# A change to a kernel

A Trainium2 kernel in Tile. Each change is traced through the code before it is run; then its result is given, and at the end why.

## The inputs

From the reference program:

~~~python
D_MODEL = 1024
BATCH = 1
SEQ = 512
DEPTH = 4
DEC_BATCH = 1
DEC_SEQ = 32
PAST_LEN = 256
CHUNK = 64
Q_BLOCK = 128
N_MIXERS = 3
N_A_LAYERS = (DEPTH + 2) // 3
N_B_LAYERS = (DEPTH + 1) // 3
N_C_LAYERS = DEPTH // 3
ROPE_THETA = 500000.0
EPS = 1e-6
D_SUB = 64
H_A = D_MODEL // (2 * D_SUB)
ROT_A = D_SUB // 4
H_B = 4
DQK_B = D_MODEL // (2 * H_B)
DV_B = D_MODEL // H_B
FORGET_BIAS = 3.0
H_C = 8
NOPE_C = 128
ROPE_C = 64
V_C = 128
Q_LORA = 384
KV_LORA = 256
D_FF = -(-8 * D_MODEL // (3 * 256)) * 256
kernel_name = 'hybrid_streaming_encoder_step'
~~~

The reference program's inputs, by name, type and shape:

~~~text
x_prompt: float32 [1, 512, 1024]
x_sample: float32 [1, 32, 1024]
c_prompt: float32 [1, 1024]
c_sample: float32 [1, 1024]
cache_a_k: float32 [2, 1, 256, 8, 128]
cache_a_v: float32 [2, 1, 256, 8, 128]
state_b_c: float32 [1, 1, 4, 128, 256]
state_b_n: float32 [1, 1, 4, 128]
state_b_m: float32 [1, 1, 4]
cache_c_kv: float32 [1, 1, 256, 256]
cache_c_kr: float32 [1, 1, 256, 64]
w_ada: float32 [4, 1024, 6144]
b_ada: float32 [4, 6144]
g_norm1: float32 [4, 1024]
g_norm2: float32 [4, 1024]
w_a_qkv: float32 [2, 1024, 3072]
a_lambda: float32 [2, 4, 64]
g_a_sub: float32 [2, 128]
w_a_o: float32 [2, 1024, 1024]
w_b_in: float32 [1, 1024, 3080]
b_b_gates: float32 [1, 8]
g_b_out: float32 [1, 1024]
w_b_out: float32 [1, 1024, 1024]
w_c_dq: float32 [1, 1024, 384]
g_c_q: float32 [1, 384]
w_c_uq: float32 [1, 384, 1536]
w_c_dkv: float32 [1, 1024, 320]
g_c_kv: float32 [1, 256]
w_c_ukv: float32 [1, 256, 2048]
w_c_o: float32 [1, 1024, 1024]
w_ffn_in: float32 [4, 1024, 5632]
w_ffn_out: float32 [4, 2816, 1024]
g_final: float32 [1024]
~~~

## The kernel

This version passes the check below. Parts that the changes do not touch are left out, as marked.

~~~python
import math
from contextlib import ExitStack, contextmanager
import concourse.bass as bass
import concourse.tile as tile
from concourse import mybir
from concourse._compat import with_exitstack
F32 = mybir.dt.float32
F32R = mybir.dt.float32r
AF = mybir.ActivationFunctionType
ALU = mybir.AluOpType
AX = mybir.AxisListType
PSUM = bass.MemoryType.PSUM
P = 128
D = 1024
KT = D // P
# ... lines 16 to 18 left out
T = SEQ + DEC
DEPTH = 4
NH = 8
# ... lines 22 to 29 left out
NEVER = float("inf")
EXP_LN, SILU = "natural_log_exp_and_others", "silu_and_others"
SPLITS = 5
NBH = 8
PACE = 1.0
MOVES = 2
RAWS = 6
LAG = 0.13
TO_PE = 0.13
BACK = 1.0
# ... lines 40 to 47 stand in the diff
        self.t = 0.0
        self.tasks = []
        self.n = 0
        self.wrote, self.read, self.busy, self.rings, self.prev = {}, {}, {}, {}, {}
        self.behind, self.first = {}, {}
        self.log, self.floor, self.idle = [], {}, []
        self.start, self.back = 0.0, BACK
    def spawn(self, prio, gen):
        self.n += 1
        self.tasks.append([prio, self.n, None, gen])
    def run(self):
        while self.tasks:
            self.fill()
            at = [(0.0 if k[2] is None else k[2](), k[0], k[1], k) for k in self.tasks]
            self.t = max(self.t, min(a[0] for a in at))
            assert self.t < NEVER, "no task can go on"
            k = min((a for a in at if a[0] <= self.t), key=lambda a: a[1:3])[3]
# ... lines 65 to 69 left out
    def later(self, gen):
        self.idle.append([gen, next(gen)])
    def fill(self, all_of_it=False):
        for k in list(self.idle):
            while k[1] is not None:
# ... lines 75 to 81 left out
            if k[1] is None:
                self.idle.remove(k)
    def note_down(self, t, issue):
        self.n += 1
        self.log.append((t, self.n, issue))
    def flush(self):
        self.log.sort(key=lambda a: a[:2])
        for _, _, issue in self.log:
            issue()
        self.log = []
        for eng, rows in self.busy.items():
            self.floor[eng] = max([self.floor.get(eng, 0.0)] + [b for _, b in rows])
    @contextmanager
    def not_before(self, done):
        keep, self.start = self.start, done
        yield
        self.start = keep
# ... lines 99 to 104 left out
    def spans(ap):
        row = ap.ap[0][0]
        p0, lo = divmod(ap.offset, row) if row else (0, ap.offset)
# ... lines 108 to 110 left out
        while len(dims) > 1 and len(los) * dims[0][1] <= 16:
            st, n = dims.pop(0)
            los = [a + i * st for a in los for i in range(n)]
        size = 1 + sum((n - 1) * st for st, n in dims)
# ... lines 115 to 117 left out
    def latest(table, ap):
        name, spans = Sched.spans(ap)
        t = 0.0
        for p0, p1, lo, hi, at in table.get(name, ()):
            if at > t and any(p0 < d and c < p1 and lo < b and a < hi for c, d, a, b in spans):
                t = at
        return t
    @staticmethod
    def note(table, ap, t):
        name, spans = Sched.spans(ap)
        rows = table.setdefault(name, [])
        for p0, p1, lo, hi in spans:
            rows[:] = [r for r in rows if not (p0 <= r[0] and r[1] <= p1 and lo <= r[2] and r[3] <= hi and r[4] <= t)]
            rows.append((p0, p1, lo, hi, t))
    def ring(self, key, bufs, name):
# ... lines 133 to 135 left out
        names.append(name)
# ... lines 137 to 140 left out
    def let_go(self, name):
        return max((r[4] for t in (self.wrote, self.read) for r in t.get(name, ())), default=0.0)
    def free(self, key, bufs):
        names = self.rings.get(key, [])
        return self.let_go(names[-bufs]) + TO_PE if len(names) >= bufs else 0.0
    def ready(self, *aps):
        return max(self.latest(self.wrote, a) for a in aps) + TO_PE
    def writable(self, ap):
        name = ap.tensor.name
        t = self.let_go(self.prev[name]) if name in self.prev else 0.0
        if name in self.behind and name not in self.first:
            if self.behind[name] not in self.first: print("ORDER", name, self.behind[name])
            t = max(t, self.first.get(self.behind[name], 0.0) + 1e-4)
        return max(t, self.latest(self.read, ap))
    def hole(self, eng, t, cost, take=True):
# ... lines 156 to 163 left out
        rows.append((t, t + cost))
        rows.sort()
        old = self.t - 150.0
        while rows and rows[0][1] < old:
            self.floor[eng] = max(self.floor.get(eng, 0.0), rows.pop(0)[1])
# ... lines 169 to 174 left out
    def begin(self, outs, t):
        for o in outs:
            self.first.setdefault(o.tensor.name, t)
    def done(self, outs, ins, read, wrote):
        for a in [*outs, *ins]:
            if getattr(self, "next", {}).get(a.tensor.name) in self.first:
                print("LATE", a.tensor.name, self.next[a.tensor.name], self.t)
        for a in ins:
            self.note(self.read, a, read)
        for o in outs:
            self.note(self.wrote, o, wrote)
# ... lines 186 to 191 left out
    def dma(self, eng, outs, ins, size, issue):
# ... lines 193 to 199 left out
        at = self.hole("DMA", t + ahead, max(size / 359e3, 0.06))
        if eng == "SP":
            t = at - ahead
        self.begin(outs, t)
        end = at + size / 359e3
# ... lines 205 to 207 left out
def on_chip(ap):
    return hasattr(ap, "offset") and not ap.tensor.name.startswith(("in_", "out_"))
class Engine:
    def __init__(self, eng, kind, sched):
        self.eng, self.kind, self.sched = eng, kind, sched
    def cost(self, name, args, kw, outs, ins):
# ... lines 214 to 219 left out
        if self.kind == "ACT":
            c = (0.05 if psum else 0.094) + n / 1200.0
            if name == "activation":
                if hasattr(kw.get("bias"), "offset") or hasattr(kw.get("scale"), "offset"):
# ... lines 224 to 232 left out
        c += 0.062 * sum(hasattr(kw.get(k), "offset") for k in ("scalar", "scalar1", "scalar2"))
        fast = name in ("tensor_scalar", "tensor_copy") and not psum and outs[0].dtype == F32
        return c + n / (1920.0 if fast else 960.0)
    def __getattr__(self, name):
        f = getattr(self.eng, name)
        def call(*args, **kw):
# ... lines 239 to 241 left out
            aps = [a for a in args if hasattr(a, "offset")]
            outs = aps[:1] + [v for k, v in kw.items() if k in ("out", "accum_out")]
            ins = aps[1:] + [v for k, v in kw.items() if k not in ("out", "accum_out") and hasattr(v, "offset")]
# ... lines 245 to 253 left out
class Tensor:
    def __init__(self, pe, sched):
        self.pe, self.sched = pe, sched
    def _held(self, out, lhs, rhs, passes, issue, turn=False):
# ... lines 258 to 270 left out
        at = max(s.t, s.ready(lhs, rhs), s.writable(out) + TO_PE)
        s.t = at + cost
        s.begin((out,), at)
        s.done((out,), (lhs, rhs), s.t + 0.2, s.t + 0.2)
        s.note_down(at, issue)
# ... lines 276 to 281 left out
def tile_trunk(ctx: ExitStack, tc: tile.TileContext, I, O):
    nc = tc.nc
    sched = Sched()
    V, S_, G = Engine(nc.vector, "DVE", sched), Engine(nc.scalar, "ACT", sched), Engine(nc.gpsimd, "POOL", sched)
    SP = Engine(nc.sync, "SP", sched)
    PE = Tensor(nc.tensor, sched)
    E = mybir.EngineType
    ctx.enter_context(tc.manual_schedule(engines={E.PE, E.DVE, E.Activation, E.Pool, E.SP}))
    at = -(-nc.sbuf_base // 32) * 32
    nc.alloc_sbuf_tensor("slots", [P, RAWS * D], F32)
    raws, los = (
        [nc.alloc_sbuf_tensor_at(f"{n}_{i}", [P, D], dt, offset=at + 4 * D * i).ap() for i in range(RAWS)]
# ... lines 294 to 299 stand in the diff
    pB = ctx.enter_context(tc.tile_pool(name="pB", bufs=1, space=PSUM))
    pO = ctx.enter_context(tc.tile_pool(name="pO", bufs=1, space=PSUM))
    uid = [0]
    def nm(s):
        uid[0] += 1
        return f"{s}_{uid[0]}"
    def ringed(t, pool, tag, bufs):
        sched.ring((id(pool), tag), bufs, t.tensor.name)
        return t
    class Banks:
        def __init__(self, n):
            self.last, self.shut = [None] * n, [True] * n
        def at(self, i):
            name = self.last[i]
            if name is None:
                return 0.0
            return sched.let_go(name) + TO_PE if self.shut[i] and name in sched.first else NEVER
        def free(self):
            return min(self.at(i) for i in range(len(self.last)))
        def get(self, kind):
            i = min(range(len(self.last)), key=self.at)
            assert self.at(i) < NEVER, "no bank"
            t = ringed(pB.tile([P, 512], F32, tag=f"b{i}", name=nm(kind)), pB, f"b{i}", 1)
            self.last[i], self.shut[i] = t.tensor.name, kind == "T"
            return t
        def done(self, *tiles):
            for t in tiles:
                if t.tensor.name in self.last:
                    self.shut[self.last.index(t.tensor.name)] = True
# ... lines 329 to 343 left out
    def t_need(*aps):
        return lambda: max(banks.free(), sched.ready(*aps))
    def need(*aps):
        return lambda: sched.ready(*aps)
# ... lines 348 to 351 left out
        def get():
            return ringed(pool.tile([P, *shape], F32, tag="S", name=nm("S")), pool, "S", bufs)
        get.free = lambda: sched.free((id(pool), "S"), bufs)
        return get
    def sb(pool, shape, tag, dt=F32, bufs=None):
        kw = {} if bufs is None else {"bufs": bufs}
        return ringed(pool.tile(list(shape), dt, tag=tag, name=nm(tag), **kw), pool, tag, bufs or 1)
    def const(name, shape):
        t = base.tile(list(shape), F32, name=f"c_{name}")
        SP.dma_start(out=t, in_=I[name])
# ... lines 362 to 364 left out
    def mul(out, a, b):
        V.tensor_tensor(out=out, in0=a, in1=b, op=ALU.mult)
    def add(out, a, b):
        V.tensor_tensor(out=out, in0=a, in1=b, op=ALU.add)
    def stt(out, a, s, b, op0, op1):
        return V.scalar_tensor_tensor(out=out, in0=a, scalar=s, in1=b, op0=op0, op1=op1)
    def act(out, x, f, bias=None, scale=None, accum=None):
        kw = {}
        if bias is not None:
            kw["bias"] = bias
        if scale is not None:
            kw["scale"] = scale
        if accum is not None:
            kw["accum_out"] = accum
        return S_.activation(out, x, f, **kw)
# ... lines 380 to 384 left out
    SP.dma_start(out=cT, in_=I["cT"])
    ident = base.tile([P, P], F32, name="ident")
    bada = base.tile([P, DEPTH, 48], F32, name="bada")
# ... lines 388 to 390 left out
    def base_constants():
        for t, n in ((ident, "ident"), (bada, "b_adaT"), (g1, "g1T"), (g2, "g2T"), (gfin, "gfT")):
            SP.dma_start(out=t, in_=I[n])
# ... lines 394 to 398 left out
    V.memset(ones_d, 1.0 / D)
# ... lines 400 to 404 left out
    def tables(name, after):
        with sched.not_before(after):
            S_.preload_act_table_set(name)
    tables(EXP_LN, last_silu)
    class Lock:
# ... lines 410 to 416 left out
        def drop(self):
            self.held = False
    def all_weights():
        stage, i = 0, 0
        for w in ordered_weights():
            if isinstance(w, int):
                stage, i = w, 0
                continue
            yield (w, G) if not isinstance(w, tuple) and (stage, i) in ON_POOL else w
            i += 1
    def ordered_weights():
# ... lines 428 to 440 stand in the diff
                yield I["w_bg"]
                for h in range(HB):
                    for z in range(6):
                        yield I["w_bh"][h, z]
                yield 10 * l + 1
                yield from (I["w_bo"][g, p] for g in range(2) for p in range(4))
            else:
                yield from (I["w_cdkv"][0], I["w_cdkv"][1], I["w_ckr"], (I["permC"], None), (I["ckvT"], None), *(I["w_cdq"][z] for z in range(3)))
                for h in range(NH):
                    yield I["w_ch"][h]
                    if h % 2 == 0:
                        yield I["w_cqr"][h // 2]
                yield 10 * l + 1
                yield from (I["w_co"][g, p] for g in range(2) for p in range(4))
            for bi in range(2):
                yield 10 * l + 2 + 2 * bi
                for t in range(11 * bi, 11 * bi + 11):
                    yield from (I["w_fin"][l, t, z] for z in range(2))
                yield 10 * l + 3 + 2 * bi
                for j in range(0, KT, 2):
                    yield from (I["w_fo"][l, bi, j], I["w_fl"][l, bi, j // 2], I["w_fo"][l, bi, j + 1])
# ... lines 462 to 473 stand in the diff
                self.before.append(last.get(i))
# ... lines 475 to 484 stand in the diff
                self.raws.append((raws[k], False))
                self.tiles.append((sb(wp, raws[k].shape, "wh", F32R, bufs=SPLITS), los[k], k))
                self.his.append(k)
            self.taken = n
            return self.tiles[:]
        def more(self, n=SPLITS):
            end = min(len(self.aps), self.taken + n)
            while True:
                k = len(self.tiles)
                if k < len(self.raws):
                    raw, eng = self.raws[k]
                    if eng is None:
                        self.tiles.append((raw, None, k))
                        continue
                    if len(self.his) < SPLITS or self.his[-SPLITS] in self.used:
                        hi = sb(wp, raw.shape, "wh", F32R, bufs=SPLITS)
                        lo = los[self.slot[k]][: raw.shape[0], : raw.shape[1]]
                        with sched.any_time():
                            split(hi, lo, raw, eng)
                        self.tiles.append((hi, lo, k))
                        self.his.append(k)
                        continue
                k = len(self.raws)
                if k >= end or not self.free(k):
                    break
# ... lines 510 to 516 stand in the diff
            self.taken += 1
            self.more(0)
            assert len(self.tiles) >= self.taken, "a weight that is held too long"
            w = self.tiles[self.taken - 1]
            self.more(more)
            return w
        def drop(self, *ws):
            self.used.update(w[2] for w in ws)
            self.more()
    feed = Feed(all_weights())
# ... lines 527 to 532 left out
    def units(us, started=False):
        n = len(us[0][1])
        for k in range(n):
            for ps, parts in us:
# ... lines 537 to 542 left out
                yield (lambda ps=ps, xx=xx: max(sched.writable(ps), sched.ready(*xx))) if k == 0 else need(*xx)
                prod(ps, w, xx, start=(k == 0), stop=(k == n - 1))
    pending = set()
    def hparts(w, a, b):
        return [(wk(w, k), (hh[:, k, a:b], hl[:, k, a:b]), lambda k=k: NEVER if (k, a) in pending else 0.0) for k in range(KT)]
    def h_units(ws, i, pss):
        a, b = HALVES[i]
        yield from units([(ps[:, : b - a], hparts(w, a, b)) for w, ps in zip(ws, pss)])
    mods = {}
    def mod_tile(l):
        mods[l] = sb(base, [P, 48, 2], "mod", bufs=2)
    def ada_rows(ps, raw, first=0):
# ... lines 555 to 572 stand in the diff
            SP.dma_start(out=raw, in_=I["w_adaT"][l, t])
            for s in range(2):
                yield "DVE", (raw,), 1.21
                V.tensor_tensor_reduce(
                    out=junk if s == 0 else raw,
                    in0=raw,
                    in1=sc[:, s],
                    scale=1.0,
                    scalar=bada[:, l, t : t + 1],
                    op0=ALU.mult,
                    op1=ALU.add,
                    accum_out=mods[l][:, t, s : s + 1],
                )
    def scale_of(l, which):
# ... lines 587 to 589 left out
        stt(a, mods[l][:, o : o + 8, :], 1.0, g[:, l, :, None].to_broadcast([P, KT, 2]), ALU.add, ALU.mult)
        return a
    class Norm:
        def __init__(self):
            self.ss = sb(nrm, [P, T], "ss", bufs=1)
            self.rs = sb(nrm, [P, T], "rs", bufs=1)
            self.last = {}
        def add(self, j, a, b, eng=None, whole=False, square=False):
            sq = sb(nrm, [P, 288], "sq", bufs=2)[:, : b - a] if j else self.ss[:, a:b]
# ... lines 599 to 604 left out
            if j == KT - 1 and not whole:
                self.last[a] = sq
            else:
                eng = eng or (G if j < KT - 2 else V)
                eng.tensor_tensor(out=self.ss[:, a:b], in0=self.ss[:, a:b], in1=sq[:, : b - a], op=ALU.add)
        def rstd(self, a, b):
            ps = t_bank()
            PE.matmul(ps[:, : b - a], ones_d, self.ss[:, a:b], start=True, stop=False)
            PE.matmul(ps[:, : b - a], ones_d, self.last[a][:, : b - a], start=False, stop=True)
            act(self.rs[:, a:b], ps[:, : b - a], AF.Ln, bias=eps)
            return act(self.rs[:, a:b], self.rs[:, a:b], AF.Exp, scale=-0.5)
        def half(self, i, am, sh, silu=False):
# ... lines 617 to 621 left out
            if b == T:
                bc = [P, KT, DEC]
                t = sb(nrm, bc, "hs", bufs=1)
                G.tensor_tensor(out=t, in0=x[:, :, c:b], in1=am[:, :, 1:2].to_broadcast(bc), op=ALU.mult)
                G.tensor_tensor(out=t, in0=t, in1=self.rs[:, None, c:b].to_broadcast(bc), op=ALU.mult)
                G.tensor_tensor(out=t, in0=t, in1=sh[:, :, 1:2].to_broadcast(bc), op=ALU.add)
                S_.copy(hh[:, :, c:b], t)
                G.tensor_tensor(out=hl[:, :, c:b], in0=t, in1=hh[:, :, c:b].bitcast(F32), op=ALU.subtract)
            for j in range(KT):
                at = self.column(j, a, c, 0, am, sh)
                pending.discard((j, a))
                yield lambda: at - PACE
        def column(self, j, a, b, side, am, sh):
            t = sb(nrm, [P, 256], "ht", bufs=4)[:, : b - a]
            at = stt(t, x[:, j, a:b], am[:, j, side : side + 1], self.rs[:, a:b], ALU.mult, ALU.mult)
            act(hh[:, j, a:b], t, AF.Identity, bias=sh[:, j, side : side + 1])
            stt(hl[:, j, a:b], t, sh[:, j, side : side + 1], hh[:, j, a:b], ALU.add, ALU.subtract)
            return at
    def residual(j, half, ps, gt):
        a, b = HALVES[half]
        c = min(b, SEQ)
        r = stt(x[:, j, a:c], ps[:, : c - a], gt[:, j, 0:1], x[:, j, a:c], ALU.mult, ALU.add)
        if b == T:
            r = stt(x[:, j, c:b], ps[:, c - a : b - a], gt[:, j, 1:2], x[:, j, c:b], ALU.mult, ALU.add)
# ... lines 646 to 649 left out
        def get(self):
            i, self.i = self.i % (5 + self.n), self.i + 1
            if i < 4:
                return (yield from mm_bank())
            if i == 4:
                return (yield from o_wait())
            yield self.sbank.free
            return self.sbank()
    def final_norm_task(norm, i, finish):
        a, b = HALVES[i]
        yield t_need(norm.ss[:, a:b], norm.last[a][:, : b - a])
        yield from finish(norm, i)
    def out_block(load, drop, parts, gt, get, order, norm=None, finish=None, gate=None):
        ws = {}
        final = {j: k for k, (j, _) in enumerate(order)}
        for k, (j, i) in enumerate(order):
            if gate is not None:
                yield gate[i]
            if j not in ws:
                ws[j] = load(j)
# ... lines 670 to 674 left out
            if final[j] == k:
                drop(j, ws.pop(j))
            if norm is not None:
                norm.add(j, a, b)
                if j == KT - 1:
                    pending.update((k, a) for k in range(KT))
                    sched.spawn(0, final_norm_task(norm, i, finish))
# ... lines 682 to 684 left out
    def paired():
        cache = {}
        def load(j):
            if j % 2 == 0:
                cache[j // 2] = feed.get()
            hi, lo, _ = cache[j // 2]
            o = (j % 2) * 512
            return hi[:, o : o + 512], lo[:, o : o + 512]
        def drop(j, w):
            if j % 2:
                feed.drop(cache[j // 2])
        return load, drop
    def ffn(l, finish, ada_queue):
        with ExitStack() as es:
            fp = es.enter_context(tc.tile_pool(name=f"ffn{l}", bufs=1, reuse_waits="tile"))
            gt = mods[l][:, 40:48, :]
            cyc = Cycle(s_pool(es, [512], 2))
            last = {}
            for bi, (t0, t1) in enumerate(((0, 11), (11, 22))):
# ... lines 704 to 717 left out
                while t < t1:
                    if ada_queue and bi == 0 and t == 2:
                        sc, junk = sb(fp, [P, 2, D], "sc"), sb(fp, [P, D], "junk")
                        G.dma_start(out=sc, in_=I["c_rep"])
                        act(sc, sc, AF.Silu)
                        sched.later(ada_dve(ada_queue, fp, sc, junk))
                    wide = 2 if t == 0 else 1
                    ts_ = range(t, t + wide)
                    ws = {q: [feed.get(), feed.get()] for q in ts_}
                    for i in range(2):
                        for q in ts_:
                            pss = []
                            for _ in range(2):
                                pss.append((yield from cyc.get()))
# ... lines 732 to 738 left out
                            if i == 1:
                                feed.drop(*ws[q])
# ... lines 741 to 744 left out
                def load(j):
                    w = feed.get()
                    if j % 2 == 0:
                        small[j] = small[j + 1] = feed.get()
                    return w, small[j], 3 * (j % 2)
                def drop(j, w):
                    feed.drop(w[0])
                    del small[j]
                    if j ^ 1 not in small:
                        feed.drop(w[1])
                def parts(w, a, b):
                    r = []
                    for k in range(11):
                        ww = wk(w[0], k) if k < 8 else wk(w[1], k - 8 + w[2])
                        uh, ul = u[t0 + k]
                        r.append((ww, (uh[:, a:b], ul[:, a:b])))
                    return r
                if bi == 1:
                    print("LEFT", [k[1] is not None for k in sched.idle])
                    sched.fill(True)
                if bi == 0:
                    yield from out_block(load, drop, parts, gt, cyc.get, BOTH)
                else:
                    yield from out_block(load, drop, parts, gt, cyc.get, last_by_half(2), Norm(), finish)
            sched.flush()
    def row_softmax(pool, ps, n, nk, scale, outs, masked):
# ... lines 771 to 776 left out
        V.tensor_scalar(out=mx[:, :n], in0=mx[:, :n], scalar1=-scale, scalar2=None, op0=ALU.mult)
        for s in range(n):
            act(outs[s], ps[:, s, :nk], AF.Exp, bias=mx[:, s : s + 1], scale=scale, accum=sm[:, s : s + 1])
# ... lines 780 to 783 left out
    def times_v(pool, pr, v, po):
# ... lines 785 to 795 left out
        for kt in range(4):
            yield need(*pts[kt])
            ks = slice(kt * P, (kt + 1) * P)
# ... lines 799 to 802 left out
    def sample_times_v(p, vs, lock, pt, out):
# ... lines 804 to 811 left out
        yield every(lock.free, o_free, need(pt))
        lock.take()
        po = o_bank()
        out.append(po)
        for h in range(4):
            c = slice(32 * h, 32 * h + 32)
# ... lines 818 to 820 left out
    class Progress:
        def __init__(self):
            self.at = {}
        def done(self, *key):
            self.at[key] = sched.t
        def count(self, *key):
            self.at[key] = self.at.get(key, 0) + 1
        def after(self, *keys):
            return lambda: 0.0 if all(k in self.at for k in keys) else NEVER
        def counted(self, n, *key):
            return lambda: 0.0 if self.at.get(key, 0) >= n else NEVER
# ... lines 832 to 834 left out
    def rope_task(pool, pr, key, ps, i, hi, lo, r, perm, cos, sin, bufs=2):
# ... lines 836 to 842 left out
        def rest():
# ... lines 844 to 850 left out
            add(r[:, a:b], r[:, a:b], t2)
            c = min(b, SEQ)
            split(hi[:, a:c], lo[:, a:c], r[:, a:c])
            if key is not None:
                pr.count(*key)
            if i == 1 and key is not None and key[0] in tails:
# ... lines 857 to 860 left out
    def layer_a(l, j, finish, early, first):
        lam_init = 0.8 - 0.6 * math.exp(-0.3 * l)
        with ExitStack() as es:
            ap = es.enter_context(tc.tile_pool(name=f"a{l}", bufs=1, reuse_waits="tile"))
            gt = mods[l][:, 16:24, :]
            pair = s_pool(es, [2, 512], 1)
            fetch = SP if first else G
            def at(shape, name, dt=F32):
                return ap.tile(list(shape), dt, name=f"a{l}_{name}")
            cos, sin, perm = at([P, T], "cos"), at([P, T], "sin"), at([P, P], "perm", F32R)
            gsub, nlam = at([P, 1], "gsub"), at([P, 1], "nlam")
            def constants(after=0.0):
                p = sb(ap, [P, 512], "p1", bufs=2)
                lam = p[:, :256].rearrange("p (a b) -> p a b", a=4)
                for t, src in ((cos, I["cosA"]), (sin, I["sinA"]), (gsub, I["gsubT"][j]), (lam, I["lam_rep"][j]), (p[:, 256 : 256 + P], I["permA"])):
                    fetch.dma_start(out=t, in_=src)
                S_.copy(perm, p[:, 256 : 256 + P])
                V.tensor_scalar(out=gsub, in0=gsub, scalar1=1.0 - lam_init, scalar2=None, op0=ALU.mult)
                lj, ls = at([P, 64], "lj"), at([P, 2], "ls")
                for s in range(2):
                    V.tensor_tensor_reduce(out=lj, in0=lam[:, 2 * s], in1=lam[:, 2 * s + 1], scale=1.0, scalar=0.0,
                                           op0=ALU.mult, op1=ALU.add, accum_out=ls[:, s : s + 1])
                with sched.not_before(after):
                    act(ls, ls, AF.Exp)
                V.tensor_scalar(out=nlam, in0=ls[:, 1:2], scalar1=ls[:, 0:1], scalar2=lam_init,
                                op0=ALU.subtract, op1=ALU.subtract)
            scale = 64 ** -0.5
            oT, o32, st, smp = {}, {}, {}, {}
# ... lines 889 to 895 stand in the diff
                    for g in range(2):
                        parts.append(sb(ap, [P, 512], tags[g], bufs=bufs))
                        SP.dma_start(out=parts[-1], in_=I["w_ada0"][i, :, 512 * g : 512 * g + 512])
                return parts
            def first_column(k, parts, am, norm):
                ps = mmb()
                for c in range(2):
                    for g in range(2):
                        yield need(parts[2 * c + g])
                        ada_rows(ps[:, c * P : (c + 1) * P], parts[2 * c + g], 4 * g)
                part = sb(nrm, [P, 256], "ht", bufs=4)[:, : 2 * P]
                S_.copy(part, ps[:, : 2 * P])
                yield need(part)
                for g in range(2):
                    PE.transpose(ps[:, (2 + g) * P : (3 + g) * P], part[:, g * P : (g + 1) * P], ident)
                s2 = sb(nrm, [P, 2, 2], "ada4", bufs=2)
                V.tensor_reduce(out=s2, in_=ps[:, 2 * P :].rearrange("p (c g s) -> p c s g", c=2, g=4)[:, :, 0:2, :], axis=AX.X, op=ALU.add)
                banks.done(ps)
                for t, g in ((KT + k, 0), (k, 1)):
                    V.tensor_scalar(out=mods[l][:, t, :], in0=s2[:, g], scalar1=bada[:, l, t : t + 1], scalar2=None, op0=ALU.add)
                V.tensor_scalar(out=am[:, k, :], in0=mods[l][:, KT + k, :], scalar1=1.0, scalar2=g1[:, l, k : k + 1], op0=ALU.add, op1=ALU.mult)
                sh = mods[l][:, 0:8, :]
                yield pg.after(("rs",))
# ... lines 919 to 922 left out
            def warm_up(ps):
                w = sb(ap, [P, 288], "xh", F32R, bufs=2)[:, :256]
                V.memset(w.bitcast(F32), 1.0)
                yield need(w)
                while sched.t < WARM:
                    PE.matmul(ps, w[:, :P], w, start=True, stop=True)
                    yield None
            def first_input(ws, am, norm, pss, past):
                for n in range(4):
                    SP.dma_start(out=x[:, 2 * n : 2 * n + 2], in_=I["xT"][:, 2 * n : 2 * n + 2])
                base_constants()
                quarter = [slice(256 * c, 256 * c + 256) for c in range(4)]
                def piece(c):
# ... lines 936 to 938 left out
                    SP.dma_start(out=two, in_=I["w_qkv"][0, 0, 0:2, :, cols].rearrange("z p n -> p z n"))
                    SP.dma_start(out=one_, in_=I["w_qkv"][0, 0, 2, :, cols])
                    return two[:, 0], two[:, 1], one_
                def cut(c, parts):
                    cols = quarter[c]
                    with sched.any_time():
                        for w, raw in zip(ws, parts):
                            split(w[0][:, cols], w[1][:, cols], raw, G if c else V)
                    pg.done("w", c)
                def sums():
                    for k in range(KT):
                        for i, (a, b) in enumerate(HALVES):
                            if i == 0:
                                norm.add(k, a, b, V, k == KT - 1, k < 3)
# ... lines 953 to 955 left out
                            yield need(sq)
                            PE.matmul(pss[1][0][:, : b - a], ones_d, sq, start=(k == 0), stop=(k == KT - 1))
                    a, b = HALVES[0]
                    yield need(norm.ss[:, a:b])
                    PE.matmul(pss[0][0][:, : b - a], ones_d, norm.ss[:, a:b], start=True, stop=True)
                    for i, (a, b) in enumerate(HALVES):
                        act(norm.rs[:, a:b], pss[i][0][:, : b - a], AF.Ln, bias=eps)
                        done = act(norm.rs[:, a:b], norm.rs[:, a:b], AF.Exp, scale=-0.5)
                    tables(SILU, done)
                    pg.done("rs")
                sched.spawn(0, sums())
# ... lines 967 to 969 left out
                for k in range(KT):
                    yield from first_column(k, rows.pop(k), am, norm)
# ... lines 972 to 977 left out
                for i in range(2):
                    SP.dma_start(out=sc[i], in_=I["c_rep"][:, i])
                    done = act(sc[i], sc[i], AF.Silu)
                tables(EXP_LN, done)
                constants(done + 1.3)
                feed.more()
                past()
            def project(h):
# ... lines 986 to 992 left out
                def past():
                    eng = fetch if h < 5 else G
                    eng.dma_start(out=ks[:, 0:PAST], in_=I["ckT"][j, g, :, h4])
                    eng.dma_start(out=vs[:, 0:2], in_=I["cv"][j, g, :, :, h4 * P : (h4 + 1) * P])
                if not (h == 0 and first):
# ... lines 998 to 1012 left out
                def tail_k(h):
                    S_.copy(smp[h][1][:, PAST:], st[h]["rk"][:, SEQ:])
                    G.dma_start(out=O["a_k"][j, h], in_=st[h]["rk"])
                tails["q"], tails["k"] = tail_q, tail_k
                def finish_unit(z, i, ps):
                    a, b = HALVES[i]
                    if z < 2:
                        n = "qk"[z]
                        sched.spawn(1, rope_task(ap, pg, (n, h), ps, i, *s[n], s["r" + n], perm, cos, sin))
# ... lines 1022 to 1025 left out
                    if i == 1:
                        G.dma_start(out=O["a_v"][j, h], in_=rv)
                        sched.spawn(1, turn_v())
# ... lines 1029 to 1041 left out
                if not (first and h == 0):
                    ws = [feed.get() for z in range(3)] if h == 0 else None
                else:
                    pp = pair()
                    pss = [[mmb() for _ in range(3)], [pp[:, 0, :], pp[:, 1, :], o_bank()]]
                    am = sb(base, [P, KT, 2], "amod", bufs=2)
                    norm = Norm()
                    ws = feed.first(3)
                    sched.spawn(0, first_input(ws, am, norm, pss, past))
                    sched.spawn(99, warm_up(pss[0][2][:, :256]))
                    for k in range(KT):
                        yield pg.after(("in", k), ("w", k // 2))
                        for i, (a, b) in enumerate(HALVES):
                            for w, ps in zip(ws, pss[i]):
                                w, xx, _ = hparts(w, a, b)[k]
                                yield need(*w, *xx)
                                prod(ps[:, : b - a], w, xx, start=(k == 0), stop=(k == KT - 1))
                    for i in range(2):
# ... lines 1060 to 1066 stand in the diff
                    constants()
                    for i in range(2):
                        pp = pair() if i else None
                        pss = [pp[:, 0, :], pp[:, 1, :], o_bank()] if i else [mmb() for _ in ws]
                        yield from h_units(ws, i, pss)
                        for z in range(3):
                            finish_unit(z, i, pss[z])
                    feed.drop(*ws)
                else:
                    for z in range(3):
                        w = feed.get()
                        if z == 2:
                            yield pg.after(("v", h - 1))
                        for i in range(2):
                            a, b = HALVES[i]
                            parts = hparts(w, a, b)
                            yield every(rope_free(2 if z < 2 else 9), banks.free, need(*parts[0][0], *parts[0][1]))
                            ps = mmb()
# ... lines 1085 to 1092 stand in the diff
                stt(p, p, rc[:, 0:1], p1, ALU.mult, ALU.add)
            def attend():
                for h in range(NH):
                    yield pg.counted(2, "q", h)
                    yield pg.counted(2, "k", h)
                    if h >= 2:
                        yield pg.after(("att", h - 2))
                    q, k = st[h]["q"], st[h]["k"]
                    pr = st[h]["pr"] = prob_tiles(ap)
                    for qt in range(4):
                        nk = (qt + 1) * P
                        qs = slice(qt * P, (qt + 1) * P)
                        yield every(pair.free, need(q[0][:, qs], q[1][:, qs], k[0][:, :nk], k[1][:, :nk]))
                        both = pair()
                        for i, (u, v) in enumerate(((0, 0), (1, 0), (0, 1))):
                            for s in range(2):
                                r = slice(64 * s, 64 * s + 64)
# ... lines 1110 to 1114 left out
            def weigh():
                for h in range(NH):
# ... lines 1117 to 1125 left out
                    sched.spawn(0, sub_norm(h, po, on))
            def sub_norm(h, po, on):
                if h >= 6:
                    yield pg.after(("proj", NH - 1))
                rs = sb(ap, [P, 512], "on", bufs=2)
# ... lines 1131 to 1133 left out
                act(rs, tp, AF.Ln, bias=eps, scale=float(D) / P)
                act(rs, rs, AF.Exp, scale=-0.5)
                if ("proj", NH - 1) in pg.at:
                    stt(on, po, gsub, rs, ALU.mult, ALU.mult)
# ... lines 1138 to 1140 left out
                else:
                    stt(o32[h][:, :SEQ], po, gsub, rs, ALU.mult, ALU.mult)
                    pg.done("kept", h)
                lock.drop()
            def attend_sample(g):
                nk = PAST + DEC
                hs = range(4 * g, 4 * g + 4)
                for h in hs:
                    yield pg.counted(2, "q", h)
                    yield pg.counted(2, "k", h)
                yield every(pair.free, need(*[t for h in range(4) for t in smp[4 * g + h][:2]]))
                ps = pair()
                for s in range(2):
                    r = slice(64 * s, 64 * s + 64)
                    for h in range(4):
                        qs, ks, _ = smp[4 * g + h]
# ... lines 1157 to 1165 left out
                ss = sb(ap, [P, 1], "ss1")
                on = sb(ap, [P, 288], "sp", bufs=2)[:, :P]
                act(on, po[:, :P], AF.Square, accum=ss)
                act(ss, ss, AF.Ln, bias=eps, scale=1.0 / P)
                act(ss, ss, AF.Exp, scale=-0.5)
                V.tensor_scalar(out=on, in0=po[:, :P], scalar1=ss, scalar2=None, op0=ALU.mult)
                lock.drop()
# ... lines 1173 to 1175 left out
                for h in range(4):
                    c = slice(32 * h, 32 * h + 32)
                    if g == 0:
                        V.tensor_scalar(out=o32[h][:, SEQ:], in0=tp[:, c], scalar1=gsub, scalar2=None, op0=ALU.mult)
# ... lines 1180 to 1182 left out
                    act(oh[:, SEQ:], tp[:, c], AF.Identity, scale=gsub)
                    stt(ol[:, SEQ:], tp[:, c], gsub, oh[:, SEQ:], ALU.mult, ALU.subtract)
                    pg.done("o", 4 + h, 2)
                pg.done("smp", g)
            sched.spawn(2, attend())
            sched.spawn(1, weigh())
            for g in range(2):
                sched.spawn(1, attend_sample(g))
            sched.spawn(1, mover(pg, oT, o32, {}))
# ... lines 1192 to 1199 stand in the diff
    def one_of(pair):
        def get():
            return pair()[:, 0, :]
        get.free = pair.free
        return get
    def head_blocks(oT, pg, gt, finish, cyc):
        for g in range(2):
            def parts(w, a, b):
                keys = ((0,),) if a == 0 else ((1,), (2,))
# ... lines 1209 to 1216 left out
    def mover(pg, oT, o32, until):
        yield pg.after(("proj", NH - 1))
        ends = []
        for h, i in [(h, i) for i in range(3) for h in range(4)] + [(h, i) for h in (4, 5) for i in range(2)]:
            key = ("kept", h, 2) if i == 2 else ("kept", h)
            yield lambda: 0.0 if ("o", h, i) in pg.at else pg.after(key, *until.get(h, ()))()
            if ("o", h, i) in pg.at:
                continue
            c = slice(SEQ, T) if i == 2 else slice(256 * i, 256 * i + 256)
            ends.append(split(oT[h][0][:, c], oT[h][1][:, c], o32[h][:, c]))
# ... lines 1227 to 1229 left out
    def layer_b(l, finish):
        with ExitStack() as es:
            bp = es.enter_context(tc.tile_pool(name="b", bufs=1, reuse_waits="tile"))
            gt = mods[l][:, 16:24, :]
# ... lines 1234 to 1237 left out
            def bconst(name, shape, src=None):
                t = bt(shape, name)
                SP.dma_start(out=t, in_=I[name] if src is None else src)
# ... lines 1241 to 1264 left out
            SP.dma_start(out=selH, in_=I["selH"])
            S_.copy(selHr, selH)
            m01, mneg = (sb(bp, [HB, T], "sg", bufs=4) for _ in range(2))
            for t, name in ((m01, "scan01"), (mneg, "scanneg")):
                SP.dma_start(out=t, in_=I[name])
# ... lines 1270 to 1276 left out
            def gates():
# ... lines 1278 to 1280 left out
                V.tensor_scalar(out=ig, in0=ig, scalar1=bg[:, 0:1], scalar2=None, op0=ALU.add)
                V.tensor_scalar(out=fx, in0=fx, scalar1=bg[:, 1:2], scalar2=None, op0=ALU.add)
# ... lines 1283 to 1286 left out
                stt(lf, fx, 0.0, e, ALU.min, ALU.subtract)
                V.tensor_tensor_scan(out=bcum, data0=m01, data1=lf, initial=0.0, op0=ALU.mult, op1=ALU.add)
# ... lines 1289 to 1291 left out
                V.tensor_tensor_scan(out=pm, data0=mneg, data1=u, initial=NEG, op0=ALU.add, op1=ALU.max)
# ... lines 1293 to 1301 left out
                V.tensor_tensor_scan(out=mseq[:, 1:nT], data0=um[:, :NCH], data1=gg[:, :NCH], initial=0.0,
                                     op0=ALU.max, op1=ALU.add)
# ... lines 1304 to 1310 left out
                add(mnew[:, 1:2], ml[:, NCH:], gg[:, NCH:])
                G.dma_start(out=O["b_m"], in_=mnew)
# ... lines 1313 to 1329 left out
                add(etmp, bcum, M)
# ... lines 1331 to 1365 left out
            def project(h):
# ... lines 1367 to 1371 left out
                if h < 2:
                    hT[h] = [(sb(bp, [P, T], "hTh", F32R, bufs=4), sb(bp, [P, T], "hTl", F32R, bufs=4)) for _ in range(2)]
# ... lines 1374 to 1381 left out
                s["sg"] = [sb(bp, [P, T], "sg", bufs=4) for _ in range(2)]
# ... lines 1383 to 1396 left out
                def v_unit(vt, i, ps):
# ... lines 1398 to 1404 left out
                    if i == 1:
                        sched.spawn(1, turn_v(vt))
                def turn_v(vt):
# ... lines 1408 to 1412 left out
                    d = slice(vt * P, (vt + 1) * P)
# ... lines 1414 to 1461 left out
            def out_rows(po, enm, n, R=slice(0, P)):
# ... lines 1463 to 1467 left out
                ss = sb(bp, [P, 1], "ssb", bufs=3)
# ... lines 1469 to 1650 left out
    def layer_c(l, finish):
        with ExitStack() as es:
            cp = es.enter_context(tc.tile_pool(name="c", bufs=1, reuse_waits="tile"))
# ... lines 1654 to 1679 left out
            class Latent:
# ... lines 1681 to 1691 left out
                def add(self, i, half, sq):
# ... lines 1693 to 1698 left out
                    if i == self.n - 1:
                        rs = sb(cp, [P, 288], "t2", bufs=1)
# ... lines 1701 to 1745 left out
            def slot(i):
# ... lines 1747 to 1877 left out
            def attend_sample(g):
# ... lines 1879 to 1883 left out
                for h in range(4):
                    o = ps[32 * h : 32 * h + 32, :nk]
                    r = slice(64 * (h % 2), 64 * (h % 2) + 64)
                    qs, ks, _ = smp[4 * g + h]
# ... lines 1888 to 1958 left out
def _layouts(d):
# ... lines 1960 to 2053 left out
    ss = np.zeros((HB, P), f)
# ... lines 2055 to 2075 left out
def kernel(**inputs):
# ... lines 2077 to 2081 left out
    I = {k: nc.dram_tensor(f"in_{k}", v.shape, mybir.dt.from_np(v.dtype), kind="ExternalInput").ap() for k, v in arrays.items()}
# ... lines 2083 to 2101 left out
~~~

## The check

Each version is built for the chip and then run in the instruction-level simulator with its race detector on. The run must end, and the outputs must be finite and agree with the reference within bounds. A version can fail by a data race, a semaphore race, a deadlock, NaN or inf, wrong values, a read of memory that it has not written, or a refusal by the build. The simulator fills memory that was never written with NaN and refuses most reads of bytes that still belong to an earlier tile. Tile gives a tile its slot at its first write; tiles of one tag take their slots in the order in which the code first writes them, while other ready work may be reordered; a deadlock over slots is found when the kernel is built.

## Change 1, to the kernel above

~~~diff
--- before.py
+++ after.py
@@ -40,8 +40,6 @@
 COLD = 7.0
 WARM = 16.0
 ON_POOL = {(10 * l + s, i) for s, i in ((0, 2), (1, 4), (1, 6), (2, 1), (2, 2)) for l in range(DEPTH)} - {(0, 2)}
-def EARLY(h, z):
-    return 0 if h == 0 else 2 if z == 2 and h < 4 else 1
 class Sched:
     same = {}
     def __init__(self):
@@ -294,6 +292,7 @@
         for n, dt in (("raw", F32), ("low", F32R))
     )
     Sched.same.update({lo.tensor.name: raw.tensor.name for raw, lo in zip(raws, los)})
+    ada = [nc.alloc_sbuf_tensor_at(f"ada_{i}", [P, D // 2], F32, offset=at + 4 * D * (RAWS - 3) + 2 * D * i).ap() for i in range(2)]
     base = ctx.enter_context(tc.tile_pool(name="base", bufs=1))
     wp = ctx.enter_context(tc.tile_pool(name="wp", bufs=4))
     nrm = ctx.enter_context(tc.tile_pool(name="nrm", bufs=1))
@@ -428,13 +427,7 @@
         for l in range(DEPTH):
             yield 10 * l
             if l % 3 == 0:
-                n = 16
-                for h in range(NH):
-                    for z in range(3):
-                        yield I["w_qkv"][l // 3, h, z]
-                        if l == 0:
-                            yield from ((I["w_adaT"][0, n + i], None) for i in range(EARLY(h, z)))
-                            n += EARLY(h, z)
+                yield from (I["w_qkv"][l // 3, h, z] for h in range(NH) for z in range(3))
                 yield 10 * l + 1
                 yield from (I["w_ao"][l // 3, g, p] for g in range(2) for p in range(4))
             elif l % 3 == 1:
@@ -462,12 +455,9 @@
     class Feed:
         def __init__(self, aps):
             self.aps, self.raws, self.tiles, self.used, self.taken, self.his = list(aps), [], [], set(), 0, []
-            n = NH * 3 + sum(EARLY(h, z) for h in range(NH) for z in range(3))
-            few = RAWS - 2
-            self.whole = False
-            self.slot = [k % few if k < n else (few + k - n if k < n + 2 else (k - 2) % few) for k in range(n + RAWS)]
-            while len(self.slot) < len(self.aps):
-                self.slot.append(self.slot[-RAWS])
+            n, few = 3 * NH, RAWS - 3
+            self.whole = 0.0
+            self.slot = [k % few if k < n else (k - n + few) % RAWS for k in range(len(self.aps))]
             last = {}
             self.before = []
             for k, i in enumerate(self.slot):
@@ -475,10 +465,10 @@
                 last[i] = k
         def free(self, k):
             if self.before[k] is None:
-                return self.whole or self.slot[k] < RAWS - 2
+                return self.whole > 0.0 or self.slot[k] < RAWS - 3
             return self.before[k] in self.used
-        def all_slots(self):
-            self.whole = True
+        def all_slots(self, at):
+            self.whole = at
             self.more()
         def first(self, n):
             for k in range(n):
@@ -510,7 +500,7 @@
                 ap = self.aps[k]
                 ap, eng = ap if isinstance(ap, tuple) else (ap, V)
                 t = raws[self.slot[k]][: ap.shape[0], : ap.shape[1]]
-                with sched.not_before(sched.let_go(t.tensor.name)):
+                with sched.not_before(max(sched.let_go(t.tensor.name), self.whole if self.before[k] is None else 0.0)):
                     SP.dma_start(out=t, in_=ap)
                 self.raws.append((t, eng))
         def get(self, more=SPLITS + 1):
@@ -555,18 +545,24 @@
         for i in range(raw.shape[-1] // P):
             k, g = first + i, i % 4
             PE.matmul(ps[32 * g : 32 * g + 32, :], sT[:, k, :], raw[:, i * P : (i + 1) * P], start=(k < 4), stop=(k >= 4))
-    def ada_pool(t, w, sc, junk, pg):
-        yield need(w[0])
-        acc = sb(nrm, [P, 2, 2], "ada4", bufs=2)
-        for s in range(2):
+    def ada_pool(tiles, sc, junk, pg):
+        def load(t, i):
+            SP.dma_start(out=ada[i], in_=I["w_adaT"][0, t, :, 512 * i : 512 * i + 512])
+        for i in range(2):
+            load(tiles[0], i)
+        for t in tiles:
+            acc = sb(nrm, [P, 2, 2], "ada4", bufs=2)
             for i in range(2):
-                o = junk[i][:, :512]
-                c = slice(512 * i, 512 * i + 512)
-                G.tensor_tensor(out=o, in0=w[0][:, c], in1=sc[s][:, c], op=ALU.mult)
-                act(o, o, AF.Identity, accum=acc[:, s, i : i + 1])
-        stt(mods[0][:, t, :], acc[:, :, 0], bada[:, 0, t : t + 1], acc[:, :, 1], ALU.add, ALU.add)
-        feed.drop(w)
-        pg.count("ada")
+                yield need(ada[i])
+                for s in range(2):
+                    o = junk[s][:, :512]
+                    G.tensor_tensor(out=o, in0=ada[i], in1=sc[s][:, 512 * i : 512 * i + 512], op=ALU.mult)
+                    act(o, o, AF.Identity, accum=acc[:, s, i : i + 1])
+                if t != tiles[-1]:
+                    load(t + 1, i)
+            stt(mods[0][:, t, :], acc[:, :, 0], bada[:, 0, t : t + 1], acc[:, :, 1], ALU.add, ALU.add)
+        pg.done("ada")
+        feed.all_slots(max(sched.let_go(a.tensor.name) for a in ada))
     def ada_dve(queue, pool, sc, junk):
         for l, t in queue:
             raw = sb(pool, [P, D], "ada", bufs=2)
@@ -889,7 +885,6 @@
             pg = Progress()
             lock = Lock()
             sc = raws[RAWS - 2 :]
-            junk = []
             def first_rows(k):
                 parts = []
                 for i, tags, bufs in ((KT + k, ("o32", "o32"), 6), (k, (("vh", "vl"), ("kh", "kl"))[k % 2], 2)):
@@ -1060,7 +1055,7 @@
                         for z in range(3):
                             finish_unit(z, i, pss[i][z])
                     feed.drop(*ws)
-                    junk.extend((sb(nrm, [P, T], "ss", bufs=1), sb(nrm, [P, T], "rs", bufs=1)))
+                    sched.spawn(1, ada_pool(early, sc, [sb(nrm, [P, T], n, bufs=1) for n in ("ss", "rs")], pg))
                 if h == 0 and first:
                     pass
                 elif h == 0:
@@ -1085,8 +1080,6 @@
                             yield from units([(ps[:, : b - a], parts)], True)
                             finish_unit(z, i, ps)
                         feed.drop(w)
-                        for _ in range(EARLY(h, z) if first else 0):
-                            sched.spawn(1, ada_pool(early.pop(0), feed.get(), sc, junk, pg))
                 pg.done("proj", h)
             def combine(p, p1, rc):
                 V.tensor_scalar(out=p1, in0=p1, scalar1=rc[:, 1:2], scalar2=nlam, op0=ALU.mult, op1=ALU.mult)
@@ -1192,8 +1185,7 @@
             for h in range(NH):
                 yield from project(h)
             if first:
-                yield pg.counted(24, "ada")
-                feed.all_slots()
+                yield pg.after(("ada",))
             yield from head_blocks(oT, pg, gt, finish, Cycle(one_of(pair), 1))
             yield pg.after(("smp", 1))
             sched.flush()
~~~

### Trace

1. The hunks, in order.
- `EARLY` is removed.
- `ada` is added: two [128, 512] F32 tensors at offset `at + 4*D*(RAWS-3) + 2*D*i`.
- `ordered_weights` no longer yields `w_adaT` tiles among the layer-0 `w_qkv` weights.
- `Feed.__init__`: `n` becomes 24, `few` 3, `whole` a time, and the slot map is new.
- `free` and `all_slots(at)` follow `whole`. `more` adds `self.whole` to the start bound.
- `ada_pool` becomes one task over all tiles. It touches `ada`, `sc`, `junk`, tag `ada4` and `mods[0]`.
- `layer_a`: `junk = []` goes, `ada_pool` is spawned once after head 0, the per-weight spawns go, and the wait becomes `pg.after(("ada",))`.

2. Addresses. With D = 1024 and RAWS = 6, `raws[3]` starts at `at + 12288` and is 4096 bytes long. `ada_0` covers 12288..14335 and `ada_1` covers 14336..16383. Both lie exactly inside slot 3, and `slots` reserves 24576 bytes, so no space is added. `sc = raws[RAWS - 2 :]` is slots 4 and 5, disjoint from slot 3. The start is 32-byte aligned, legal for F32.

3. Slot map. For k = 0..23 the slot is k % 3. After that it is (k - 21) % 6: k = 24, 25, 26 give 3, 4, 5 and k = 27, 28, 29 give 0, 1, 2. The last earlier users of slots 0, 1, 2 are k = 21, 22, 23, so `before` is 21, 22, 23, in load order. From k = 30 each slot's previous user is k - 6, the same period as the old tail. `before` is None only for k = 0, 1, 2 and 24, 25, 26.

4. Do three slots starve the feed in layer 0? `first(3)` takes k = 0..2 and fills `his` to 3. `feed.more()` in `first_input` finds `free(3)` false, since 0 is unused, and stops. `feed.drop(*ws)` marks 0, 1, 2 used and loads 3, 4, 5. Splits: tiles 3 and 4 pass `len(self.his) < SPLITS`, and tile 5 needs `his[-5]` = 0, which is used. At head 1, z = 0, `get()` takes tile 3. Its drop frees slot 0 for k = 6, and only one weight is held at a time. Middle trip k = 12: slot 0, before = 9, dropped already. Last, k = 23: slot 2, before = 20, dropped. The assertion "a weight that is held too long" therefore does not fire.

5. Can the output weights block? k = 24 needs `self.whole > 0.0`. `get` for k = 23 calls `more(0)` with end = 24, so k = 24 is not demanded there. `head_blocks` comes after `yield pg.after(("ada",))`. `pg.done("ada")` stores `("ada",)` and `after` looks up that same tuple, so the key matches. `pg.done` is followed by `all_slots` with no yield between, so `whole` is set and `more` has run before the main task resumes. `ada_pool` needs no feed weight, so no cycle forms.

6. Weight order and engines. `all_weights` counts `i` per stage. The `w_adaT` tuples used to raise `i` within stage 0. The only stage-0 entry of `ON_POOL` would be (0, 2), which is removed. Stage 1 restarts at 0. Nothing else moves to Pool.

7. Tile count. The removed `EARLY` gave heads 1..3 1+1+2 each (12) and heads 4..7 three each (12): 24, with DRAM tiles 16..39. The old wait was `counted(24, "ada")` and old code popped `early` once per tile, so `early` holds 24 indices paired with 16..39 in order. Its definition is left out. `load(t + 1, i)` is right for consecutive values: 16 first, 17 next, 39 last. The final trip skips the load because `t != tiles[-1]` is false.

8. Arithmetic. For each half i and sample s, Pool multiplies `ada[i]` by `sc[s][:, 512*i : 512*i+512]` and ScalarE sums into `acc[:, s, i]`. The `stt` gives acc(:,0) + bada + acc(:,1) per s, the old expression. `acc` has four columns, all written before the read. `junk[s]` is [128, 512] inside [128, 544]. All Pool operands are SBUF, as the Trainium skill's GPSIMD page requires.

9. Reuse of `ada[i]`. The order is the DMA, two Pool reads, then the DMA of t + 1 into the same half. It is the same tensor name, so both the model's `latest(self.read, ap)` and Tile's access history see a write after read. Tile generates the wait from the dependency. The ScalarE sum does not touch `ada`.

10. Is the handover from `ada` to `raw_3` ordered? `Sched.same` does not name `ada`, so the model keeps separate tables. Issue follows the sorted time in `flush`, so the DMA of k = 24 must be noted after the last `ada` read. `more` uses `not_before(max(let_go(raw_3), self.whole))`, with `whole` the latest access time of both halves, and `at - ahead` in `dma` does not go below the requested time on the printed lines. Program order is then correct. For the hardware wait, the names differ but the addresses overlap. `raw_k` and `low_k` share addresses the same way: Sched's `same` table exists for that overlap. PE reads of `low_k` are followed by a DMA into `raw_k` with no other printed ordering, so Tile's tracking has to reach across names by address. The printed lines show no separate registration that `ada` lacks. This is the riskiest point.

11. Slots 4 and 5. The last Pool read of `sc` belongs to the same instruction as the last `ada[1]` read. `let_go("raw_4")` or `let_go("raw_5")` and `whole` both bound the new DMAs. Ordered.

12. Is `sc` written before `ada_pool` reads it? `first_input` loads `sc` and applies Silu after its last column. `ada_pool` is spawned once every head-0 product is noted, and those need every ("in", k). It then issues two DMAs and waits on `need(ada[0])`, which does not name `sc`. `first_input` has priority 0, and its visible tail has no yield before the `sc` writes. Lines 972 to 977 are left out. The time in hand is the k = 7 products plus a DMA latency, shorter than the old margin. On the printed lines the writes are noted first, and the Pool reads then wait for them.

13. Are `ss` and `rs` safe as scratch? The new tiles are created where the old ones were, after head 0's columns and products. `rs` is last read by those columns, and `writable` holds the first write behind the previous tile. The next printed `Norm()` uses come in output blocks, after the `ada` wait. Tag `ada4` with 2 buffers was last used by `first_column`, and later accumulators follow one another in creation order.

14. Names. `ada_0` and `ada_1` could meet `nm("ada")` only at uid 1. That tag is used in the ffn, long after many other names, so they do not meet. `on_chip` accepts the prefix.

15. Forecast. Counts, keys, slots and arithmetic close. The riskiest new access is the DMA of weight 24 into `raw_3` over `ada`. It is closed by `not_before(max(sched.let_go(t.tensor.name), self.whole ...))` together with address-based dependencies. The remaining doubt is a race there, or an early read of `sc`. A pass is expected.

Verdict before the run: it passes the check (chance of passing: 80 in 100).

### Result

The version passed the check.

## Why change 1 passed

A near version read memory that it had not written, or went out of bounds:

~~~text
RuntimeError: Attempt to read data for sbuf tensor ada_0_69 (id: 19) accessed memory that's potentially conflicting with
  - raw_3_60 (line 291, id: 10)
~~~

From that version to this one:

~~~diff
--- before.py
+++ after.py
@@ -457,5 +457,5 @@
             self.aps, self.raws, self.tiles, self.used, self.taken, self.his = list(aps), [], [], set(), 0, []
             n, few = 3 * NH, RAWS - 3
-            self.whole = False
+            self.whole = 0.0
             self.slot = [k % few if k < n else (k - n + few) % RAWS for k in range(len(self.aps))]
             last = {}
@@ -466,8 +466,8 @@
         def free(self, k):
             if self.before[k] is None:
-                return self.whole or self.slot[k] < RAWS - 3
+                return self.whole > 0.0 or self.slot[k] < RAWS - 3
             return self.before[k] in self.used
-        def all_slots(self):
-            self.whole = True
+        def all_slots(self, at):
+            self.whole = at
             self.more()
         def first(self, n):
@@ -501,5 +501,5 @@
                 ap, eng = ap if isinstance(ap, tuple) else (ap, V)
                 t = raws[self.slot[k]][: ap.shape[0], : ap.shape[1]]
-                with sched.not_before(sched.let_go(t.tensor.name)):
+                with sched.not_before(max(sched.let_go(t.tensor.name), self.whole if self.before[k] is None else 0.0)):
                     SP.dma_start(out=t, in_=ap)
                 self.raws.append((t, eng))
@@ -563,5 +563,5 @@
             stt(mods[0][:, t, :], acc[:, :, 0], bada[:, 0, t : t + 1], acc[:, :, 1], ALU.add, ALU.add)
         pg.done("ada")
-        feed.all_slots()
+        feed.all_slots(max(sched.let_go(a.tensor.name) for a in ada))
     def ada_dve(queue, pool, sc, junk):
         for l, t in queue:
~~~

The place most likely to break is the first output weight. With `n = 24` and `few = 3`, weight 24 maps to slot (24 - 24 + 3) % 6 = 3, whose 4096 bytes are exactly `ada[0]` and `ada[1]`. `Sched` keeps its tables by tensor name and no printed line adds `ada` to `Sched.same`, so `sched.let_go` on `raws[3]` sees nothing of the ada loads or Pool reads. It falls to 0.0 if that name was never noted.

Issue order comes from `self.log.sort` over modelled times, so calling `all_slots` last in Python is not enough. The load also needs a late time. `all_slots(max(sched.let_go(a.tensor.name) for a in ada))` and `self.whole if self.before[k] is None` supply it.

The near version opened the slots with `True` and bounded the load by `let_go` alone. Its message shows a read of `ada_0_69` on bytes that conflict with `raw_3_60`. The likely pair is a Pool `tensor_tensor` read of `ada[0]`, sorted after the early DMA of weight 24. The deciding rule, that the simulator refuses most reads of bytes now belonging to another tensor, this read of `ada_0_69` among them, comes from the stated check and the message; the name-keyed bound comes from the code. The start handling inside `dma` is partly left out.

On a chip. No chip run of this version is shown, and a pass in the simulator leaves that open.

The trace in hindsight. The forecast was right. Step 10 decided it: it found that "the model keeps separate tables", that "Issue follows the sorted time in `flush`", and that `whole` bounds the DMA of weight 24. Recounted: 12288, 14336, 24576 bytes; slots 3, 4, 5 for weights 24 to 26; `before` 21 to 23; 12 + 12 = 24 tiles; 544 columns. Step 7 rests on the left-out definition of `early`. Step 12 rests on lines left out of `first_input` and on a guessed timing margin. Step 10's address-based dependencies are inferred. The pass settles, in the simulator, the doubts of step 15: no race over slot 3, no early read of `sc`.

To carry over. When a change lays a second named tensor over a staging slot and issue order is sorted by a model keyed on names, check that the slot's next load is bounded by the last access under the other name, not only by the order of the Python calls.
